# A change to a kernel

A Trainium2 kernel in raw Bass for eight cores. Each change is traced through the code before it is run; then its result is given, and at the end why.

## The inputs

From the reference program:

~~~python
D_MODEL = 1024
BATCH = 2
SEQ = 8192
DEPTH = 1
HEAD_DIM = 128
ATT_HEADS = 4
DILATED_PAIRS = ((128, 1), (512, 4), (2048, 16))
N_DIL_GROUPS = len(DILATED_PAIRS)
Q_W = N_DIL_GROUPS * ATT_HEADS * HEAD_DIM
KV_W = ATT_HEADS * HEAD_DIM
POOL_WINDOWS = (2, 4, 8, 16)
N_POOL_GROUPS = len(POOL_WINDOWS)
POOL_GROUP_DIM = 128
POOL_W = N_POOL_GROUPS * POOL_GROUP_DIM
MIX_W = KV_W + POOL_W
IN_W = Q_W + 2 * KV_W + POOL_W
BLOCK = 128
ROT_DIM = HEAD_DIM // 4
ROT_HALF = ROT_DIM // 2
ROPE_THETA = 500000.0
N_MEM = 256
X_HEADS = 4
X_W = X_HEADS * HEAD_DIM
D_FF = ((8 * D_MODEL // 3 + 255) // 256) * 256
EPS = 1e-6
NEG_INF = -1e30
kernel_name = "hybrid_pool_dilated_attn_block"
def setup_inputs(seed: int = 0) -> dict:
    key = jax.random.key(seed)
    ks = jax.random.split(key, 24)
    f32 = jnp.float32
    def w(k, shape, fan_in):
        return jax.random.normal(k, shape, f32) * (fan_in ** -0.5)
    def gain(k, shape):
        return 1.0 + 0.02 * jax.random.normal(k, shape, f32)
    x = jax.random.normal(ks[0], (BATCH, SEQ, D_MODEL), f32)
    mem = jax.random.normal(ks[1], (BATCH, N_MEM, D_MODEL), f32)
    offset = jax.random.randint(ks[2], (BATCH, 1), 0, 4096, dtype=jnp.int32)
    positions = jnp.arange(SEQ, dtype=jnp.int32)[None, :] + offset
    return {
        "x": x,
        "mem": mem,
        "positions": positions,
        "mix_norm_g": gain(ks[3], (DEPTH, D_MODEL)),
        "w_in": w(ks[4], (DEPTH, D_MODEL, IN_W), D_MODEL),
        "q_norm_g": gain(ks[5], (DEPTH, HEAD_DIM)),
        "k_norm_g": gain(ks[6], (DEPTH, HEAD_DIM)),
        "pool_w": w(ks[7], (DEPTH, N_POOL_GROUPS, POOL_GROUP_DIM, POOL_GROUP_DIM), POOL_GROUP_DIM),
        "pool_scale": gain(ks[8], (DEPTH, POOL_W)),
        "w_out": w(ks[9], (DEPTH, MIX_W, D_MODEL), MIX_W),
        "cross_norm_g": gain(ks[10], (DEPTH, D_MODEL)),
        "mem_norm_g": gain(ks[11], (DEPTH, D_MODEL)),
        "w_cq": w(ks[12], (DEPTH, D_MODEL, X_W), D_MODEL),
        "w_ckv": w(ks[13], (DEPTH, D_MODEL, 2 * X_W), D_MODEL),
        "cq_norm_g": gain(ks[14], (DEPTH, HEAD_DIM)),
        "ck_norm_g": gain(ks[15], (DEPTH, HEAD_DIM)),
        "w_co": w(ks[16], (DEPTH, X_W, D_MODEL), X_W),
        "ffn_norm_g": gain(ks[17], (DEPTH, D_MODEL)),
        "w_gate_up": w(ks[18], (DEPTH, D_MODEL, 2 * D_FF), D_MODEL),
        "w_down": w(ks[19], (DEPTH, D_FF, D_MODEL), D_FF),
    }
~~~

## The kernel

This version passes the check below. Parts that the changes do not touch are left out, as marked.

~~~python
import contextlib
import numpy as np
import concourse.bass as bass
import concourse.mybir as mybir
from concourse.bass_utils import run_bass_kernel_spmd
F32 = mybir.dt.float32
BF16 = mybir.dt.bfloat16
I32 = mybir.dt.int32
AF = mybir.ActivationFunctionType
ALU = mybir.AluOpType
N_CORES = 8
TOK = 2048
HALO = 2048
D = 1024
# ... lines 15 to 20 left out
C_QG, C_KG = 36, 37
NCOL = 38
SC = float(128.0 ** -0.5)
EPSV = 1e-6
# ... lines 25 to 27 left out
UNITS = [(_T, "k") for _T in range(4)] + [(_T, "v") for _T in range(4)]
for _T in range(4, 32):
    if _T < 16:
        UNITS += [(_T, "k"), (_T, "v")]
    else:
        UNITS += [(_T, "v"), (_T, "q0"), (_T, "q1"), (_T, "q2"), (_T, "k")]
        if _T == 16:
            UNITS += [(15, "u"), (16, "u")]
        elif _T < 28:
            UNITS += [(_T, "u")]
        elif _T == 31:
            UNITS += [(t, "u") for t in range(28, 32)]
NU = len(UNITS)
# ... lines 41 to 46 stand in the diff
    PAIRS += [(_T, ("k",))] if _T < 16 else [(_T, ("q0", "q1")), (_T, ("q2", "k"))]
PAIR = numbered(PAIRS)
PAIR_OF = {(T, ws[-1]): (T, ws) for T, ws in PAIRS}
SLOTS = NU + 5
# ... lines 51 to 74 left out
    return 2 + sum(1 for v in NORM_SLOT.values() if v < k)
def gu_buffer(j):
    return {0: 0, 1: 2}.get(j, 1 - j % 2)
def gu_loads(j):
# ... lines 79 to 84 stand in the diff
    return T % 8 if T < 16 else T % 4
def v_stores(i, T=32):
    return 16 * sum(1 for t in range(T) if v_buffer(t) == i)
def turned_lag(T):
    return 6 if T < 31 else 5
def last_reader_of_x(T):
    return max(n for (t, _), n in UNIT.items() if t == T)
def scaled_counts(n):
    return (2 * (n + 1), 2 * (n + 1), 0) if n < 4 else (2 * (n + 1), 8 + n - 3, n - 3)
def build_program():
# ... lines 95 to 97 left out
    xn_d = dt("xn", [16, 128, 1024], F32)
# ... lines 99 to 118 left out
    with es:
        arena = es.enter_context(nc.sbuf_tensor("arena", [128, ARENA_BYTES // 4], F32))
        psall = es.enter_context(nc.psum_tensor("psall", [128, 8 * 512], F32))
        psb = [psall[:, i * 512:(i + 1) * 512] for i in range(8)]
# ... lines 123 to 133 left out
        def ap2(v, p0, npart, col0, dims):
            pstride = v.ap[0][0]
            return bass.AP(v.tensor, v.offset + p0 * pstride + col0, [[pstride, npart]] + [list(d) for d in dims])
        cols = view(0, NCOL, F32)
        ident = view(256, 128, BF16)
# ... lines 139 to 149 left out
        QT = [[view(SLAB[h] + 8 * KB + g * 4 * KB, 2048, BF16) for g in range(3)] for h in range(4)]
        wch = [view(108 * KB + c * 8 * KB, 4096, BF16) for c in range(6)]
        xb = view(156 * KB, 3 * 4096, BF16)
        xrow = [view(172 * KB + i * 4 * KB, 1024, F32) for i in range(2)]
        Z = 181 * KB + 256
        qs = [view(Z + i * 2 * KB, 1024, BF16) for i in range(3)]
        rt1 = [view(Z + 6 * KB + i * 2 * KB, 256, F32) for i in range(2)]
        rt2 = [view(Z + 7 * KB + i * 2 * KB, 256, F32) for i in range(2)]
        vst = [view(Z + 10 * KB + i * KB, 512, BF16) for i in range(4)]
        ust = [view(Z + 14 * KB + i * KB, 512, BF16) for i in range(3)]
        vst += [view(Z + (14 + i) * KB, 512, BF16) for i in range(4)]
        dst = [view(Z + 17 * KB + i * KB, 512, BF16) for i in range(2)]
        sqb1 = [view(Z + 19 * KB + i * KB, 512, BF16) for i in range(2)]
# ... lines 163 to 213 left out
        def col(i):
            return cols[:, i:i + 1]
        def xs(T, kc):
            return xb[:, x_place(T) + kc * 128:x_place(T) + kc * 128 + 128]
        S0, RR, EP, SQ, RQ = 0, 32, 64, 96, 160
        def st(base, i, n=1):
            return stat[:, base + i:base + i + n]
# ... lines 221 to 223 left out
        l_row = [sem(f"l_row{i}") for i in range(2)]
        l_wst = [sem(f"l_wst{i}") for i in range(4)]
        l_cols, l_tab, l_gain, l_ident = [sem("l_" + n) for n in ("cols", "tab", "gain", "ident")]
# ... lines 227 to 237 left out
        s_unit, s_gram, s_tr, s_conv, s_pmm = [sem("s_" + n) for n in ("unit", "gram", "tr", "conv", "pmm")]
        s_wA, s_wD, s_wP = [sem("s_w" + n) for n in "ADP"]
        s_init, s_ang, s_trig, s_poolw = [sem("s_" + n) for n in ("init", "ang", "trig", "poolw")]
        s_ms = sem("s_ms")
        s_s0, s_ep, s_rrl, s_rr = [sem("s_" + n) for n in ("s0", "ep", "rrl", "rr")]
        s_sq, s_red, s_rql, s_rq, s_qs, s_rope, s_ropet = [sem("s_" + n) for n in ("sq", "red", "rql", "rq", "qs", "rope", "ropet")]
        s_vst, s_ust, s_dst, s_pooled = [sem("s_" + n) for n in ("vst", "ust", "dst", "pooled")]
        s_trA, s_trD = sem("s_trA"), sem("s_trD")
        s_S, s_exp, s_pt, s_pv, s_rdl, s_rd, s_fin = [sem("s_" + n) for n in ("S", "exp", "pt", "pv", "rdl", "rd", "fin")]
# ... lines 247 to 253 left out
        def s_items(h, r4, g):
# ... lines 255 to 273 left out
            else:
                for k in [1, 3, 5, 7, 9, 11, 13, 15, 2, 4, 6, 8, 10, 12, 14, 0, 16]:
# ... lines 276 to 279 left out
                    elif k == 0:
                        pc = 512 + 448
                    elif k == 16:
# ... lines 283 to 286 left out
                    out.append((pc, 4 * n, kt[:, c0:c0 + 128],
                                ap2(QT[h][0], 0, 128, r4 * 128 + i0, [[512, 4], [1, n]]),
                                v1[vi][:, k * 128:(k + 1) * 128], (i0, [[128, 4], [1, n]])))
            return out
        def den_items(pt, g):
            if g == 2:
                return [(ap2(pt, 0, 128, hf * 128, [[256, 4], [1, 128]]), 0, [[1, 512]]) for hf in range(2)]
# ... lines 294 to 298 left out
        GU = [(half, fg, fl, t2) for half in range(2) for fg in range(11)
              for fl, t2 in ([(0, 0), (1, 0), (0, 1), (1, 1)] if fg == 0 else [(0, 0), (0, 1), (1, 0), (1, 1)])]
        DN = [(half, og, ol, t2) for half in range(2) for og in range(4) for ol in range(2) for t2 in range(2)]
        def pe_program(pe):
# ... lines 303 to 311 stand in the diff
                        pe.wait_ge(s_ust, UU[(T5, what5)])
                    else:
                        pe.wait_ge(s_qs, QK[(T5, what5)])
                pe.wait_ge(l_x[X_OF[T]], 16)
                n0 = 2 * W_ORDER.index(c)
                new = UNITS.index(next(u for u in UNITS if u[1] == what)) == s
                for kc in range(8):
# ... lines 319 to 323 left out
                    elif new and kc % 4 == 0:
# ... lines 325 to 328 left out
                    ins = pe.matmul(psb[bank], lhsT=xs(T, kc), rhs=wch[c][:, kc * 512:(kc + 1) * 512],
                                    start=kc == 0, stop=kc == 7)
                ins.then_inc(s_unit, 1)
            def gram(T):
                pe.wait_ge(l_x[X_OF[T]], 16)
                if T > 0:
                    pe.wait_ge(s_s0, T)
                for kc in range(8):
                    ins = pe.matmul(psb[7][:, 0:128], lhsT=xs(T, kc), rhs=xs(T, kc), start=kc == 0, stop=kc == 7)
                ins.then_inc(s_gram, 1)
            def turn(p):
                T, whats = PAIRS[p]
# ... lines 341 to 349 stand in the diff
                ins.then_inc(s_tr, 1)
            def conv(T):
                first = T == 16
                if first:
                    pe.wait_ge(l_bm, 16)
# ... lines 355 to 367 stand in the diff
                    b0 = (512 if first else 0) + g * 128
                    pe.matmul(bank[:, g * 128:(g + 1) * 128], lhsT=un[:, g * 128:(g + 1) * 128], rhs=Bm[:, b0:b0 + 128],
                              start=True, stop=False)
                    ins = pe.matmul(ap2(bank, 0, 128, g * 128, [[8, 16]]), lhsT=up[:, g * 128:(g + 1) * 128],
                                    rhs=Bedge[:, g * 16:(g + 1) * 16], start=False, stop=not first)
                    if first:
                        ins = pe.matmul(ap2(bank, 0, 128, g * 128, [[8, 16]]), lhsT=un[:, g * 128:(g + 1) * 128],
                                        rhs=Bedge[:, 64 + g * 16:64 + (g + 1) * 16], start=False, stop=True)
                ins.then_inc(s_conv, 1)
            def pmm(T):
# ... lines 378 to 380 left out
                for g in range(4):
                    ins = pe.matmul(psb[pool_bank(T)][:, g * 128:(g + 1) * 128], lhsT=poolw[:, g * 128:(g + 1) * 128],
                                    rhs=dst[T % 2][:, g * 128:(g + 1) * 128], start=True, stop=True)
                ins.then_inc(s_pmm, 1)
            def slot_rest(s):
                for back in (5, 3, 2):
                    if not 0 <= s - back < NU:
                        continue
                    u = UNITS[s - back]
                    if back == 5 and u in PAIR_OF:
                        turn(PAIR[PAIR_OF[u]] - 1)
                    if back == 3 and u[1] == "u" and u[0] >= 16:
                        pmm(u[0])
                    if back == 2 and u[1] == "u" and u[0] >= 16:
                        conv(u[0])
            seen = -1
            for s in range(NU):
# ... lines 398 to 404 stand in the diff
            def S_stage(u):
                h, r4, g = ATT[u]
                b0 = 2 * (u % 2)
                if u >= 2:
                    pe.wait_ge(s_exp, u - 1)
                if u == 0:
                    pe.wait_ge(s_vst, 32)
                    pe.wait_ge(s_qs, len(QK))
# ... lines 413 to 419 stand in the diff
                ins.then_inc(s_S, 1)
            def PV_stage(u):
                h, r4, g = ATT[u]
# ... lines 423 to 428 left out
                if g == 2 and c >= 2:
                    pe.wait_ge(s_fin, c - 1)
# ... lines 431 to 434 left out
                for n_, (pc, n, _, _, vt, (oc, od)) in enumerate(its):
                    pe.matmul(ap2(psb[nb_], 0, 128, oc, od), lhsT=vt, rhs=pt[:, pc:pc + n],
                              start=first and n_ == 0, stop=g == 0 and n_ == len(its) - 1)
                dens = den_items(pt, g)
                for n_, (mv, oc, od) in enumerate(dens):
                    ins = pe.matmul(ap2(psb[db_], 0, 128, oc, od), lhsT=ones, rhs=mv, start=first and n_ == 0,
                                    stop=g == 0 and n_ == len(dens) - 1)
                ins.then_inc(s_pv, 1)
# ... lines 443 to 449 left out
            def sum_bank(u):
                x = SUM[u] - 1
                if x < 2:
                    pe.wait_ge(s_exp, NA)
                else:
                    pe.wait_ge(s_sum, x - 1)
# ... lines 456 to 463 stand in the diff
                    src = attnT[:, kc * TOK + tb * 512: kc * TOK + tb * 512 + 512] if kc < 4 else \
                        pooled[:, (kc - 4) * TOK + tb * 512:(kc - 4) * TOK + tb * 512 + 512]
                    ins = pe.matmul(bank, lhsT=wout[:, kc * 1024 + oc * 128: kc * 1024 + oc * 128 + 128], rhs=src,
                                    start=kc == 0, stop=kc == 7)
                ins.then_inc(s_op, 1)
            def cross_out(tb, oc):
                bank = sum_bank(("c", tb, oc))
# ... lines 471 to 474 left out
                for kc in range(4):
                    ins = pe.matmul(bank, lhsT=wco[:, kc * 1024 + oc * 128: kc * 1024 + oc * 128 + 128],
                                    rhs=oc_[tb % 2][:, kc * 512:(kc + 1) * 512], start=kc == 0, stop=kc == 3)
                ins.then_inc(s_co, 1)
            def norm_sums(name, dens, n=512):
                i = NORM[name]
                bank = psb[6] if name == ("f", 3) else psb[7]
                if name == "mem":
                    pe.wait_ge(s_fin, 16)
# ... lines 484 to 489 left out
                for kc in range(8):
                    pe.wait_ge(s_nsq, 8 * i + kc + 1)
                    pe.matmul(bank[:, 0:n], lhsT=ones, rhs=rsq[kc][:, 0:n], start=kc == 0, stop=kc == 7).then_inc(s_nmm, 1)
            def mem_key(hh):
# ... lines 494 to 497 left out
                for kc in range(8):
                    if hh == 0 and kc % 4 == 0:
                        pe.wait_ge(l_wckv[kc // 4], 16)
                    ins = pe.matmul(psb[2 + hh % 2][:, 0:256], lhsT=wckv[:, kc * 1024 + hh * 128: kc * 1024 + hh * 128 + 128],
                                    rhs=memn[:, kc * 256:(kc + 1) * 256], start=kc == 0, stop=kc == 7)
                ins.then_inc(s_mk, 1)
# ... lines 504 to 508 left out
            def mem_value(mt):
                for kc in range(8):
                    ins = pe.matmul(psb[4 + mt], lhsT=memn[:, kc * 256 + mt * 128: kc * 256 + mt * 128 + 128],
                                    rhs=wckv[:, kc * 1024 + 512: kc * 1024 + 1024], start=kc == 0, stop=kc == 7)
                ins.then_inc(s_mv, 1)
            def query(k):
# ... lines 515 to 522 left out
                for kc in range(8):
                    ins = pe.matmul(psb[2 + k % 2], lhsT=wcq[:, kc * 512 + hh * 128: kc * 512 + hh * 128 + 128],
                                    rhs=hn[tb % 2][:, kc * 512:(kc + 1) * 512], start=kc == 0, stop=kc == 7)
                ins.then_inc(s_cq, 1)
# ... lines 527 to 596 left out
            for half in range(2):
                for n, (hf, fg, fl, t2) in enumerate(GU):
                    if hf != half:
                        continue
                    if fl == 0 and t2 == 0:
                        pe.wait_ge(l_wgu[gu_buffer(11 * half + fg)], 16 * gu_loads(11 * half + fg))
# ... lines 603 to 606 left out
                    if fg == 0 and fl == 0:
                        pe.wait_ge(s_nrm, 8 * (NORM[("f", 2 * half + t2)] + 1))
# ... lines 609 to 611 left out
                    for kc in range(8):
                        ins = pe.matmul(psb[2 + (2 * n) % 4], lhsT=w[:, kc * 512 + fl * 128: kc * 512 + fl * 128 + 128],
                                        rhs=hnh[:, kc * 1024 + t2 * 512: kc * 1024 + t2 * 512 + 512], start=kc == 0, stop=kc == 7)
                    ins.then_inc(s_g, 1)
# ... lines 616 to 621 left out
                    for kc in range(8):
                        ins = pe.matmul(psb[3 + (2 * n) % 4], lhsT=w[:, kc * 512 + 256 + fl * 128: kc * 512 + 256 + fl * 128 + 128],
                                        rhs=hnh[:, kc * 1024 + t2 * 512: kc * 1024 + t2 * 512 + 512], start=kc == 0, stop=kc == 7)
                    ins.then_inc(s_u, 1)
# ... lines 626 to 632 left out
                for on, (hf, og, ol, t2) in enumerate(DN):
# ... lines 634 to 638 left out
                    if on % 16 == 0:
                        pe.wait_ge(s_act, 44 * (half + 1))
# ... lines 641 to 644 left out
                    for f in range(22):
                        ins = pe.matmul(psb[on % 2], lhsT=wdn[m % 2][:, f * 256 + ol * 128: f * 256 + ol * 128 + 128],
                                        rhs=actv[f][:, t2 * 512:(t2 + 1) * 512], start=f == 0, stop=f == 21)
                    ins.then_inc(s_dn, 1)
        def turned_wait(pe, p):
            T, whats = PAIRS[p]
            if T < 16:
                pe.wait_ge(s_trD, p + 1)
            elif whats[0] == "q0":
                pe.wait_ge(s_trD, T + 1)
            else:
                pe.wait_ge(s_trA, T - 15)
        def act_program(act):
# ... lines 658 to 661 left out
            act.activation(out=ap2(SS, 0, 128, 16, ss3), in_=a3, func=AF.Sin)
            act.activation(out=ap2(SS, 0, 128, 0, ss3), in_=a3, func=AF.Sin, scale=-1.0)
            act.wait_ge(s_ang, 2)
            act.activation(out=cosT, in_=ang2, func=AF.Sin).then_inc(s_trig, 1)
            def scale_w(n, ks):
# ... lines 667 to 669 left out
                for k in ks:
                    kc = hf * 4 + k
                    act.activation(out=wch[c][:, kc * 512:(kc + 1) * 512], in_=wst[n % 4][:, k * 512:(k + 1) * 512],
                                   func=AF.Copy, scale=col(C_MIX + kc)).then_inc(s_wA, 1)
# ... lines 674 to 681 left out
                    act.wait_ge(s_wP, nP)
                act.dma_start(out=wst[n % 4], in_=w_in_d[c, hf]).then_inc(l_wst[n % 4], 16)
            def row_rms(T):
                i = T % 4
# ... lines 686 to 711 stand in the diff
                act.wait_ge(s_red, QK[(T, whats[-1])])
                act.wait_ge(s_ep, T + 1)
                act.activation(out=a, in_=st(SQ, (p % 4) * 8, 4 * len(whats)), func=AF.Ln, bias=st(EP, T % 4)).then_inc(s_rql, 1)
                act.wait_ge(s_rql, p + 1)
                act.activation(out=a, in_=a, func=AF.Exp, scale=-0.5).then_inc(s_rq, 1)
            def turned(p):
# ... lines 718 to 721 left out
                pb = psb[6].bitcast(BF16)
                act.activation(out=ap2(QT[0][2], 0, 128, 8 * (T - 16), [[10 * KB, 4], [128, 16], [1, 8]]),
                               in_=ap2(pb, 0, 128, 0, [[128, 4], [1, 16], [16, 8]]), func=AF.Copy, scale=col(C_QG))
                act.activation(out=ap2(KT[0], 0, 128, T * 128, [[10 * KB, 4], [1, 128]]),
                               in_=ap2(pb, 0, 128, 512, [[128, 4], [1, 128]]), func=AF.Copy, scale=col(C_KG)).then_inc(s_trA, 1)
            def evict(u):
                T, what = u
                act.wait_ge(s_unit, UNIT[u])
                act.wait_ge(s_rr, T + 1)
# ... lines 731 to 744 stand in the diff
                if T >= 18:
                    act.wait_ge(s_pmm, T - 17)
                if T == 16:
                    act.wait_ge(l_vst[7], 32)
                act.activation(out=dst[T % 2], in_=psb[pool_bank(T)], func=AF.Copy).then_inc(s_dst, 1)
            def pool_out(T):
# ... lines 751 to 754 left out
                act.activation(out=ap2(pooled, 0, 128, (T - 16) * 8, [[2048, 4], [128, 16], [1, 8]]),
                               in_=ap2(psb[pool_bank(T)], 0, 128, 0, [[128, 4], [8, 16], [1, 8]]), func=AF.Copy).then_inc(s_pooled, 1)
            def unit_at(s):
                return UNITS[s] if 0 <= s < NU else None
            def slot_rest(s):
                u = unit_at(s - 1)
                if u is not None and u[1] in "uv":
                    evict(u)
                elif u is not None:
                    square(u)
                for back in (6, 5):
                    w = unit_at(s - back)
                    if w in PAIR_OF and back == turned_lag(w[0]):
                        turned(PAIR[PAIR_OF[w]] - 1)
                for late, lag in ((0, 4), (1, 3)):
                    w = unit_at(s - lag)
                    if w is not None and w[1] == "u" and w[0] >= 16 and (w[0] >= 28) == bool(late):
                        pool_out(w[0])
                for late, lag in ((0, 3), (1, 2)):
                    w = unit_at(s - lag)
                    if w is not None and w[1] == "u" and w[0] >= 16 and (w[0] >= 28) == bool(late):
                        pool_in(w[0])
                if u in PAIR_OF:
                    inverse(PAIR[PAIR_OF[u]] - 1)
            seen = -1
            for s in range(NU):
                T = max(t for t, _ in UNITS[:s + 1])
# ... lines 782 to 789 stand in the diff
                if UNITS[s] == (3, "k"):
                    scale_w(2, (1, 3))
                    scale_w(3, (1, 3))
                if UNITS[s][1] == "k" and T in (4, 5):
                    load_w(2 * T - 4)
                    load_w(2 * T - 3)
                if UNITS[s][1] == "k" and T in (9, 10, 11, 12):
                    load_w(T - 1)
                if s + 1 < NU and UNITS[s][1] == "v" and T < 16:
                    if T in W_SCALED:
                        scale_w(W_SCALED[T], (0, 2))
            def den_inverse(c):
                if c == 0:
                    act.wait_ge(s_unit, NU)
                if c >= 2:
                    act.wait_ge(s_fin, c - 1)
# ... lines 806 to 808 left out
                act.activation(out=rdt[c % 2], in_=rdt[c % 2], func=AF.Exp, scale=-1.0).then_inc(s_rd, 1)
            for u in range(NA):
                if u < 5:
                    slot_rest(NU + u)
                if u < 4:
                    act.wait_ge(s_unit, NU)
# ... lines 815 to 818 left out
                act.activation(out=Pt[u % 4], in_=psall[:, b0 * 512:(b0 + 2) * 512], func=AF.Exp,
                               scale=float(128.0 ** 0.5)).then_inc(s_exp, 1)
# ... lines 821 to 823 left out
            def norm_root(name, n=512):
                i = NORM[name]
                bank = psb[6] if name == ("f", 3) else psb[7]
# ... lines 827 to 830 left out
                if i == 1:
                    act.wait_ge(s_fin, 16)
                act.wait_ge(s_nmm, 8 * (i + 1))
                act.activation(out=rsd[i % 2][:, 0:n], in_=bank[:, 0:n], func=AF.Ln, bias=col(C_EPS), scale=1.0 / D).then_inc(s_rsl, 1)
                act.wait_ge(s_rsl, i + 1)
                act.activation(out=rsd[i % 2][:, 0:n], in_=rsd[i % 2][:, 0:n], func=AF.Exp, scale=-0.5).then_inc(s_rsd, 1)
            def mem_key(hh):
# ... lines 838 to 840 left out
                act.activation(out=msq[hh % 2], in_=psb[2 + hh % 2][:, 0:256], func=AF.Square).then_inc(s_mksq, 1)
            def mem_root(hh):
# ... lines 843 to 845 left out
                act.activation(out=msd[hh % 2], in_=psb[6][:, 0:256], func=AF.Ln, bias=col(C_EPS), scale=1.0 / 128).then_inc(s_mkl, 1)
                act.wait_ge(s_mkl, hh + 1)
                act.activation(out=msd[hh % 2], in_=msd[hh % 2], func=AF.Exp, scale=-0.5).then_inc(s_mkr, 1)
            def den_root(k):
# ... lines 850 to 854 left out
                act.activation(out=rdn[k % 2], in_=rdn[k % 2], func=AF.Exp, scale=-1.0).then_inc(s_crd, 1)
            def query_square(k):
# ... lines 857 to 861 left out
                act.activation(out=sqb[k % 2], in_=psb[2 + k % 2], func=AF.Square).then_inc(s_cqsq, 1)
            def query_root(k):
# ... lines 864 to 866 left out
                act.activation(out=sdr[k % 2], in_=psb[6], func=AF.Ln, bias=col(C_EPS), scale=1.0 / 128).then_inc(s_cql, 1)
                act.wait_ge(s_cql, k + 1)
                act.activation(out=sdr[k % 2], in_=sdr[k % 2], func=AF.Exp, scale=-0.5).then_inc(s_cqr, 1)
# ... lines 870 to 885 left out
            for mt in range(2):
                act.wait_ge(s_mv, mt + 1)
                act.activation(out=vc[:, mt * 512:(mt + 1) * 512], in_=psb[4 + mt], func=AF.Copy).then_inc(s_vc, 1)
# ... lines 889 to 912 left out
        def dve_program(dve):
            dve.memset(ones, 1.0).then_inc(s_init, 1)
            dve.wait_ge(l_cols, 16)
            dve.memset(cols[:, C_EPS:C_EPS + 1], EPSV).then_inc(s_init, 1)
            dve.memset(cols[0:32, C_QG:C_KG + 1], 1.0).then_inc(s_init, 1)
# ... lines 918 to 920 left out
            def chain(ins):
                steps[0] += 1
                ins.then_inc(s_angd, 1)
# ... lines 924 to 941 left out
            def scale_w(n, ks):
                c, hf = W_ORDER[n // 2], n % 2
                dve.wait_ge(l_wst[n % 4], 16 * (n // 4 + 1))
                for k in ks:
                    kc = hf * 4 + k
                    dve.tensor_scalar(out=wch[c][:, kc * 512:(kc + 1) * 512], in0=wst[n % 4][:, k * 512:(k + 1) * 512],
                                      scalar1=col(C_MIX + kc), scalar2=None, op0=ALU.mult).then_inc(s_wD, 1)
# ... lines 949 to 952 left out
            def row_sum(T):
                i = T % 4
                if T == 0:
                    dve.wait_ge(l_ident, 16)
                if T >= 4:
# ... lines 958 to 971 stand in the diff
                T, what = u
                pair = next(p for p in PAIRS if p[0] == T and what in p[1])
                p, j = PAIR[pair] - 1, pair[1].index(what)
                dve.wait_ge(s_sq, n)
                if p >= 4:
                    dve.wait_ge(s_rql, p - 3)
                dve.tensor_reduce(out=st(SQ, (p % 4) * 8 + j * 4, 4), in_=sqb1[(n - 1) % 2].rearrange("p (h d) -> p h d", h=4),
                                  axis=mybir.AxisListType.X, op=ALU.add).then_inc(s_red, 1)
            def normed(p):
                T, whats = PAIRS[p]
                dve.wait_ge(s_rq, p + 1)
# ... lines 983 to 989 stand in the diff
            def turned(p):
# ... lines 991 to 997 stand in the diff
                    dve.wait_ge(s_wA, 24)
                    dve.wait_ge(s_wD, 16)
                    dve.wait_ge(s_wP, 8)
                dve.wait_ge(s_tr, p + 1)
                if T < 16:
                    dve.tensor_scalar(out=ap2(KT[0], 0, 128, T * 128, [[10 * KB, 4], [1, 128]]),
                                      in0=ap2(pb, 0, 128, 0, [[128, 4], [1, 128]]), scalar1=col(C_KG), scalar2=None,
                                      op0=ALU.mult).then_inc(s_trD, 1)
                else:
                    for g in range(2):
                        ins = dve.tensor_scalar(out=ap2(QT[0][g], 0, 128, 8 * (T - 16), [[10 * KB, 4], [128, 16], [1, 8]]),
                                                in0=ap2(pb, 0, 128, g * 512, [[128, 4], [1, 16], [16, 8]]), scalar1=col(C_QG),
                                                scalar2=None, op0=ALU.mult)
                    ins.then_inc(s_trD, 1)
            def slot_rest(s):
                if 2 <= s < NU + 2 and UNITS[s - 2] in PAIR_OF:
                    normed(PAIR[PAIR_OF[UNITS[s - 2]]] - 1)
                if 1 <= s < NU + 1 and UNITS[s - 1][1] not in "uv":
                    reduce(UNITS[s - 1])
                for back in (6, 5):
                    if 0 <= s - back < NU and UNITS[s - back] in PAIR_OF and back == turned_lag(UNITS[s - back][0]):
                        turned(PAIR[PAIR_OF[UNITS[s - back]]] - 1)
            seen = -1
            for s in range(NU):
                T = max(t for t, _ in UNITS[:s + 1])
# ... lines 1023 to 1026 left out
                if UNITS[s] == (3, "k"):
                    scale_w(2, (0, 2))
                    scale_w(3, (0, 2))
                if UNITS[s][1] == "v" and T < 16:
# ... lines 1031 to 1054 left out
            def finish(c):
                h, r4 = c // 4, c % 4
                if c == 0:
                    dve.wait_ge(s_unit, NU)
                dve.wait_ge(s_rd, c + 1)
                dve.tensor_tensor(out=attnT[:, h * 2048 + r4 * 512:h * 2048 + (r4 + 1) * 512], in0=psb[4 + c % 2], in1=rdt[c % 2],
                                  op=ALU.mult).then_inc(s_fin, 1)
# ... lines 1062 to 1157 left out
            def down(on):
                half, og, ol, t2 = DN[on]
# ... lines 1160 to 1185 left out
        def pool_program(pool):
            def wload(out, in_, s):
                pool.dma_start(out=out, in_=in_, max_dma_last_dim=4096).then_inc(s, 16)
            def load_x(i):
                T0, n = X_LOADS[i]
                o = xb[:, x_place(T0):x_place(T0) + n * 1024].rearrange("p (t c) -> p t c", t=n)
                if 12 <= T0 < 22:
                    pool.wait_ge(s_unit, max(last_reader_of_x(t) for t in range(T0 - 12, T0 - 12 + n)))
                elif T0 >= 22:
                    pool.wait_ge(s_unit, max(last_reader_of_x(t) for t in (T0 - 6, T0 - 5)))
# ... lines 1196 to 1202 left out
            def scale_w(n, ks):
# ... lines 1204 to 1206 left out
                for k in ks:
                    kc = hf * 4 + k
                    pool.tensor_scalar(out=wch[c][:, kc * 512:(kc + 1) * 512], in0=wst[n % 4][:, k * 512:(k + 1) * 512],
                                       scalar1=col(C_MIX + kc), scalar2=None, op0=ALU.mult).then_inc(s_wP, 1)
            def rope(p):
# ... lines 1212 to 1226 left out
                pool.tensor_tensor(out=ap2(tg, 0, 128, 0, wide), in0=ap2(q_, 0, 128, 0, heads), in1=gain, op=ALU.mult).then_inc(s_ropet, 1)
# ... lines 1228 to 1230 left out
                pool.tensor_tensor(out=ap2(t1, 0, 128, 0, t3), in0=ap2(tg, 0, 128, 0, t3), in1=cc, op=ALU.mult).then_inc(s_ropet, 1)
                pool.tensor_tensor(out=ap2(t2, 0, 128, 0, t3), in0=swp, in1=sn, op=ALU.mult).then_inc(s_ropet, 1)
                pool.wait_ge(s_ropet, 3 * p + 3)
                pool.tensor_tensor(out=src, in0=ap2(t1, 0, 128, 0, t3), in1=ap2(t2, 0, 128, 0, t3), op=ALU.add).then_inc(s_rope, 1)
# ... lines 1235 to 1259 left out
            pool.wait_ge(s_unit, NU)
# ... lines 1261 to 1329 left out
            for half in range(2):
                for j in range(11 * half if half else 4, 11 * half + 11):
                    load_gu(j)
                for m in range(4 * half if half else 2, 4 * half + 4):
                    load_dn(m)
        def sp_program(sp):
            def load_w(n):
                c, hf = W_ORDER[n // 2], n % 2
                sp.dma_start(out=wst[n % 4], in_=w_in_d[c, hf]).then_inc(l_wst[n % 4], 16)
            def store_v(T):
                sp.wait_ge(s_vst, T + 1)
# ... lines 1341 to 1351 stand in the diff
            load_w(1)
            sp.wait_ge(l_x[1], 16)
            load_w(2)
            load_w(3)
# ... lines 1356 to 1363 stand in the diff
                if T == 8:
                    sp.wait_ge(s_ang, 2)
                    sp.dma_start(out=psc, in_=psc_d).then_inc(l_psc, 16)
                    sp.dma_start(out=pwf, in_=pw_d).then_inc(l_pwf, 16)
            def load_v(h):
                i = h % 2
                vd = v_dram[h]
                if h == 0:
# ... lines 1372 to 1378 stand in the diff
                    sp.wait_ge(s_unit, NU)
                if h >= 2:
                    sp.wait_ge(s_pv, 12 * (h - 1))
                sp.dma_start(out=v16[i].rearrange("p (a c) -> p a c", a=2),
                             in_=vd.rearrange("(a p r) d -> p a (r d)", a=2, r=16)).then_inc(l_v16[i], 16)
                sp.dma_start(out=v4[i].rearrange("p (a c) -> p a c", a=5),
                             in_=vd[1536:4096].rearrange("(a p r) d -> p a (r d)", a=5, r=4)).then_inc(l_v4[i], 16)
                sp.dma_start(out=v1[i].rearrange("p (a c) -> p a c", a=17),
                             in_=vd[1920:4096].rearrange("(a p) d -> p a d", a=17)).then_inc(l_v1[i], 16)
            def load_h(tb):
                sp.wait_ge(s_S, 12 * min(tb + 2, 4))
                sp.dma_start(out=hT[:, tb * 4096:(tb + 1) * 4096], in_=xr_d[tb]).then_inc(l_h[tb], 16)
# ... lines 1391 to 1396 left out
            sp.wait_ge(s_pv, 36)
            sp.dma_start(out=memf, in_=mem_d).then_inc(l_memf, 16)
            load_h(2)
            load_h(3)
            for on, (half, og, ol, t2) in enumerate(DN):
                oc, tb = og * 2 + ol, half * 2 + t2
                sp.wait_ge(s_ost, on + 1)
                sp.dma_start(out=outT_v[:, oc, tb * 512:(tb + 1) * 512], in_=ost[on % 3]).then_inc(l_ost[on % 3], 16)
            for i in range(3):
                sp.wait_ge(l_ost[i], 16 * len(range(i, 32, 3)))
# ... lines 1407 to 1432 left out
def _tables(first):
# ... lines 1434 to 1438 left out
    for g, w in enumerate((2, 4, 8, 16)):
# ... lines 1440 to 1448 left out
        back = np.arange(96, 128)[:, None] - 128
# ... lines 1450 to 1481 left out
def kernel(x, mem, positions, mix_norm_g, w_in, q_norm_g, k_norm_g, pool_w, pool_scale, w_out,
# ... lines 1483 to 1487 left out
    B, S, _ = x.shape
# ... lines 1489 to 1554 left out
~~~

## The check

Each version is built for the chip and then run in the instruction-level simulator with its race detector on. The run must end, and the outputs must be finite and agree with the reference within bounds. A version can fail by a data race, a semaphore race, a deadlock, NaN or inf, wrong values, a read of memory that it has not written, or a refusal by the build. The simulator fills memory that was never written with NaN and refuses most reads of bytes that still belong to an earlier tile.

## Change 1, to the kernel above

~~~diff
--- before.py
+++ after.py
@@ -41,6 +41,11 @@
 UNIT = numbered(UNITS)
 QK = numbered([u for u in UNITS if u[1] not in "uv"])
 UU = numbered([u for u in UNITS if u[1] == "u"])
+EARLY = UNITS.index((16, "v"))
+def unit_bank(s):
+    return s % 5 if s < EARLY else (2, 3, 4, 0, 1, 5)[(s - EARLY) % 6]
+def bank_before(s):
+    return max((r for r in range(s) if unit_bank(r) == unit_bank(s)), default=None)
 PAIRS = []
 W_SCALED = {8: 4, 9: 5, 10: 6, 11: 7, 12: 8, 13: 9, 14: 10, 15: 11}
 for _T in range(32):
@@ -79,6 +84,8 @@
     return sum(1 for i in range(j + 1) if gu_buffer(i) == gu_buffer(j))
 def x_place(T):
     return 4096 * ((T // 4 + 2) % 3) + 1024 * (T % 4) if T < 16 else 2048 * ((T // 2 - 8) % 3) + 1024 * (T % 2)
+def turn_bank(p):
+    return 5 + p % 2 if p < 16 else 6
 def pool_bank(T):
     return {30: 4, 31: 5}.get(T, 7)
 def v_buffer(T):
@@ -303,9 +310,12 @@
             def unit(s):
                 T, what = UNITS[s]
                 c = W_COL[what]
-                bank = s % 6
-                if s >= 6:
-                    T5, what5 = UNITS[s - 6]
+                bank = unit_bank(s)
+                back = bank_before(s)
+                if bank == 5 and back is None:
+                    turned_wait(pe, 14)
+                if back is not None:
+                    T5, what5 = UNITS[back]
                     if what5 == "v":
                         pe.wait_ge(s_vst, T5 + 1)
                     elif what5 == "u":
@@ -341,9 +351,11 @@
                 if p == 0:
                     pe.wait_ge(l_ident, 16)
                 pe.wait_ge(s_rope, p + 1)
-                if p >= 1:
+                if 2 <= p < 16:
+                    turned_wait(pe, p - 2)
+                elif p >= 16:
                     turned_wait(pe, p - 1)
-                pb = psb[6].bitcast(BF16)
+                pb = psb[turn_bank(p)].bitcast(BF16)
                 nh = 4 * len(whats)
                 for h in range(nh):
                     ins = pe.transpose(out=pb[:, h * 128:(h + 1) * 128], in_=qs[p % 3][:, h * 128:(h + 1) * 128], identity=ident)
@@ -355,13 +367,11 @@
                     pe.wait_ge(l_edge, 16)
                 pe.wait_ge(s_ust, UU[(T, "u")])
                 if first:
-                    pe.wait_ge(s_s0, 16)
+                    pe.wait_ge(s_s0, 17)
                 elif T < 30:
                     pe.wait_ge(s_pooled, T - 16)
                 elif T == 30:
                     pe.wait_ge(s_qs, len(QK))
-                else:
-                    pe.wait_ge(s_ust, UU[(28, "u")])
                 bank = psb[pool_bank(T)]
                 un, up = ust[T % 3], ust[(T - 1) % 3]
                 for g in range(4):
@@ -398,7 +408,7 @@
                 T = max(t for t, _ in UNITS[:s + 1])
                 if T > seen:
                     seen = T
-                    if T < 16:
+                    if T < 17:
                         gram(T)
                 unit(s)
                 slot_rest(s)
@@ -413,7 +423,7 @@
                     pe.wait_ge(s_trA, 16)
                     pe.wait_ge(s_trD, 32)
                 if u <= 1:
-                    pe.wait_ge(s_ust, UU[(30 + u, "u")])
+                    pe.wait_ge(s_ust, UU[(29 + 2 * u, "u")])
                 for (pc, n, kst, qmv, _, _) in s_items(h, r4, g):
                     b = b0 + pc // 512
                     ins = pe.matmul(psb[b][:, pc % 512: pc % 512 + n], lhsT=kst, rhs=qmv, start=True, stop=True)
@@ -456,8 +466,8 @@
                 return psb[x % 2]
             def out_unit(tb, oc):
                 bank = sum_bank(("o", tb, oc))
-                if tb == 0 and oc == 0:
-                    pe.wait_ge(s_fin, 16)
+                if oc == 0:
+                    pe.wait_ge(s_fin, 13 + tb)
                 for kc in range(8):
                     if tb == 0 and oc == 0 and kc % 4 == 0:
                         pe.wait_ge(l_wout[kc // 4], 16)
@@ -686,26 +696,26 @@
                 if T >= 4:
                     act.wait_ge(s_vst, T - 3)
                 act.wait_ge(s_init, 3)
-                if T < 16:
+                if T < 17:
                     act.wait_ge(s_s0, T + 1)
                 else:
-                    act.wait_ge(s_ms, T - 15)
+                    act.wait_ge(s_ms, T - 16)
                 act.activation(out=st(RR, i), in_=st(S0, i), func=AF.Ln, bias=col(C_EPS),
-                               scale=1.0 if T < 16 else 1.0 / D).then_inc(s_rrl, 1)
+                               scale=1.0 if T < 17 else 1.0 / D).then_inc(s_rrl, 1)
                 act.wait_ge(s_rrl, T + 1)
                 act.activation(out=st(RR, i), in_=st(RR, i), func=AF.Exp, scale=-0.5).then_inc(s_rr, 1)
             def row_square(T):
                 i = T % 4
-                act.wait_ge(l_row[T % 2], 16 * ((T - 16) // 2 + 1))
+                act.wait_ge(l_row[(T + 1) % 2], 16 * ((T - 17) // 2 + 1))
                 act.wait_ge(s_ep, T - 3)
                 act.wait_ge(s_rrl, T - 3)
-                act.activation(out=xrow[T % 2], in_=xrow[T % 2], func=AF.Square, accum_out=st(S0, i)).then_inc(s_ms, 1)
+                act.activation(out=xrow[(T + 1) % 2], in_=xrow[(T + 1) % 2], func=AF.Square, accum_out=st(S0, i)).then_inc(s_ms, 1)
             def square(u):
                 n = QK[u]
                 act.wait_ge(s_unit, UNIT[u])
                 if n > 2:
                     act.wait_ge(s_red, n - 2)
-                act.activation(out=sqb1[(n - 1) % 2], in_=psb[(UNIT[u] - 1) % 6], func=AF.Square).then_inc(s_sq, 1)
+                act.activation(out=sqb1[(n - 1) % 2], in_=psb[unit_bank(UNIT[u] - 1)], func=AF.Square).then_inc(s_sq, 1)
             def inverse(p):
                 T, whats = PAIRS[p]
                 a = st(RQ, (p % 4) * 8, 4 * len(whats))
@@ -731,14 +741,14 @@
                 if what == "v":
                     if T >= 8:
                         act.wait_ge(l_vst[v_buffer(T)], v_stores(v_buffer(T), T))
-                    act.activation(out=vst[v_buffer(T)], in_=psb[(UNIT[u] - 1) % 6], func=AF.Copy,
+                    act.activation(out=vst[v_buffer(T)], in_=psb[unit_bank(UNIT[u] - 1)], func=AF.Copy,
                                    scale=st(RR, T % 4)).then_inc(s_vst, 1)
                 else:
                     if T >= 18:
                         act.wait_ge(s_conv, min(T - 17, 16))
                     if T < 18:
                         act.wait_ge(l_vst[4 + T % 3], 32)
-                    act.activation(out=ust[T % 3], in_=psb[(UNIT[u] - 1) % 6], func=AF.Copy,
+                    act.activation(out=ust[T % 3], in_=psb[unit_bank(UNIT[u] - 1)], func=AF.Copy,
                                    scale=st(RR, T % 4)).then_inc(s_ust, 1)
             def pool_in(T):
                 act.wait_ge(s_conv, T - 15)
@@ -782,8 +792,6 @@
                 slot_rest(s)
                 if T > seen:
                     seen = T
-                    if T == 16:
-                        row_square(16)
                     row_rms(T)
                 if UNITS[s][1] == "q0" and 17 <= T < 31 or UNITS[s] == (16, "u"):
                     row_square(T + 1)
@@ -958,14 +966,14 @@
                     dve.wait_ge(s_rr, T - 3)
                     whats = ("k",) if T - 4 < 16 else ("q2", "k")
                     dve.wait_ge(s_rq, PAIR[(T - 4, whats)])
-                if T < 16:
+                if T < 17:
                     dve.wait_ge(s_gram, T + 1)
                     dve.scalar_tensor_tensor(out=junkD, in0=psb[7][:, 0:128], scalar=1.0 / D, in1=ident, op0=ALU.mult, op1=ALU.mult,
                                              accum_out=st(S0, i)).then_inc(s_s0, 1)
                     dve.wait_ge(s_s0, T + 1)
                 else:
-                    dve.wait_ge(s_ms, T - 15)
-                dve.tensor_scalar(out=st(EP, i), in0=st(S0, i), scalar1=128 * EPSV if T < 16 else 128 * EPSV / D, scalar2=128 * EPSV * EPSV,
+                    dve.wait_ge(s_ms, T - 16)
+                dve.tensor_scalar(out=st(EP, i), in0=st(S0, i), scalar1=128 * EPSV if T < 17 else 128 * EPSV / D, scalar2=128 * EPSV * EPSV,
                                   op0=ALU.mult, op1=ALU.add).then_inc(s_ep, 1)
             def reduce(u):
                 n = QK[u]
@@ -983,7 +991,7 @@
                 if p >= 3:
                     dve.wait_ge(s_tr, p - 2)
                 for j, what in enumerate(whats):
-                    bank = (UNIT[(T, what)] - 1) % 6
+                    bank = unit_bank(UNIT[(T, what)] - 1)
                     dve.tensor_tensor(out=ap2(qs[p % 3], 0, 128, j * 512, [[128, 4], [1, 128]]),
                                       in0=ap2(psb[bank], 0, 128, 0, [[128, 4], [1, 128]]),
                                       in1=ap2(stat, 0, 128, RQ + (p % 4) * 8 + j * 4, [[1, 4], [0, 128]]), op=ALU.mult).then_inc(s_qs, 1)
@@ -991,7 +999,7 @@
                 T, whats = PAIRS[p]
                 if whats[0] == "q2":
                     return
-                pb = psb[6].bitcast(BF16)
+                pb = psb[turn_bank(p)].bitcast(BF16)
                 if p == 0:
                     dve.wait_ge(s_init, 3)
                 if p == 16:
@@ -1341,11 +1349,11 @@
                 sp.dma_start(out=v_dram[:, T * 128:(T + 1) * 128, :].rearrange("h t d -> t h d"),
                              in_=vst[v_buffer(T)].rearrange("p (h d) -> p h d", h=4)).then_inc(l_vst[v_buffer(T)], 16)
             def load_row(T):
-                if T < 18:
-                    sp.wait_ge(s_unit, last_reader_of_x(13 if T == 16 else 15))
+                if T < 19:
+                    sp.wait_ge(s_unit, last_reader_of_x(13 if T == 17 else 15))
                 else:
-                    sp.wait_ge(s_ms, T - 17)
-                sp.dma_start(out=xrow[T % 2], in_=xn_d[T - 16]).then_inc(l_row[T % 2], 16)
+                    sp.wait_ge(s_ms, T - 18)
+                sp.dma_start(out=xrow[(T + 1) % 2], in_=xn_d[T - 16]).then_inc(l_row[(T + 1) % 2], 16)
             sp.dma_start(out=tab, in_=tab_d).then_inc(l_tab, 16)
             sp.dma_start(out=cols, in_=cols_d).then_inc(l_cols, 16)
             load_w(0)
@@ -1356,8 +1364,6 @@
             for T in range(32):
                 store_v(T)
                 if T == 14:
-                    load_row(16)
-                if T == 16:
                     load_row(17)
                 if 16 <= T < 30:
                     load_row(T + 2)
@@ -1372,7 +1378,7 @@
                     for b in range(8):
                         sp.wait_ge(l_vst[b], v_stores(b))
                 if h == 0:
-                    sp.wait_ge(s_ms, 16)
+                    sp.wait_ge(s_ms, 15)
                 if h <= 1:
                     sp.wait_ge(s_unit, max(last_reader_of_x(t) for t in range(20, 28)))
                 if h == 1:
~~~

### Trace

1. Hunks in order.
   - `unit_bank`, `bank_before`: projection banks become s%5 before EARLY, then a permuted cycle of six.
   - `turn_bank`: banks 5 and 6 alternate for p < 16, then bank 6.
   - `unit`: waits on the bank's previous unit, plus `turned_wait(pe, 14)` at the first use of bank 5.
   - `turn`: waits for p-2 when 2 <= p < 16.
   - `conv`: `s_s0` 17; the T=31 wait on (28,"u") is removed.
   - `gram`: a 17th run, for T=16.
   - `S_stage`: waits on (29,"u") and (31,"u").
   - `out_unit`: `s_fin` 13+tb at each oc=0.
   - Row statistics: T=16 moves to the gram; `s_ms` counts shift by one; `xrow`/`l_row` parity flips.
   - `load_row(16)` removed; `load_v` waits `s_ms` 15.

2. EARLY by hand. T=0..3 k then v give 8 units (s 0..7); T=4..15 give 24 (s 8..31). So (16,"v") is s=32 and EARLY=32. T=16 runs v,q0,q1,q2,k at 32..36, then (15,u) 37, (16,u) 38. T=17..27 take 6 each: 39..104. T=28..30 take 5 each: 105..119. T=31 has v,q0,q1,q2,k at 120..124 and u28..u31 at 125..128. NU=129.

3. Bank continuity. Early s=27..31 use banks 2,3,4,0,1. From s=32 the order is 2,3,4,0,1,5, so s=32 follows 27 in bank 2 and s=36 follows 31 in bank 1. Each has a `bank_before`. s=37 has bank 5 and back None, so it takes `turned_wait(pe, 14)`. From s=38 the previous user is s-6: bank 2, back 32. Early s=5 has back 0.

4. Does waiting on `s_vst >= T5+1` or `s_qs >= QK` cover every reader of the bank? For k/q, the `square` read precedes `normed` through `s_sq`, `s_red`, `s_rq`, and `s_qs` is last. For early k units the PE waits a unit one slot closer. At s, PE waits on s-5, and `normed` for a unit at s' runs at DVE slot s'+2. PE unit s'+5 therefore needs DVE slot s'+2, which needs ACT `inverse` at s'+1. In a paired (q2,k), q2 is normed only at k's slot +2: q0 at 33 is normed with q1 at slot 36, needing unit 34; reuse is s=39. q2 at 35 with k at 36: slot 38; reuse 41. No cycle there.

5. Transpose banks. Pairs p=0..15 are one per T; bank 5 for odd p, 6 for even. `turn(p)` for p>=2 waits `s_trD >= p-1`, which is `turned` of p-2, the last reader of that bank. p=16 uses bank 6 and waits `turned_wait(15)`, `s_trD >= 16`; that count, in order, covers p=14. Is the p=15 read in bank 5 before unit s=37? The unit waits only `turned_wait(pe, 14)`, i.e. `s_trD >= 15`, so p=13 (bank 5) and p=14 are evicted, but pair 15 also uses 5+15%2 = 6. Bank 5 is for p even: 5+0=5, 5+1=6. So p even is bank 5, odd is bank 6. The last bank-5 user is p=14, and `s_trD >= 15` closes it. p=16 in bank 6 follows p=15 by `s_trD >= 16`.

6. Is p=14's `turn` issued on PE before s=37? (14,"k") is s=28, turned on PE in slot 33; DVE `turned` follows at slot 34. (15,"k") is s=30, slot 35, also in order. So neither deadlock nor a later write to bank 5 by p=14 remains. `turn(15)` at PE slot 35 waits p-2=13, bank 6, DVE slot 32. ACT's `turned` uses `psb[6]` and serves only T>=16 q2 pairs, p>=17, bank 6. Consistent.

7. `qs[p % 3]` reuse: `normed` waits `s_tr >= p-2`, unchanged.

8. Gram 16. PE issues `gram(16)` at s=32, waiting `l_x[X_OF[16]]` and `s_s0 >= 16`. x(16) sits at x_place 0, and T=12..21 loads wait for readers of T-12: tile 4's last reader is early. x_place(16): 2048*(0%3)=0; tiles 4..7 occupy 4096*((1+2)%3)=0. T=16 replaces tile 4, and `load_x` waits on `last_reader_of_x(T0-12)`, a unit count which follows `gram(4)` in PE order. Does that reading also cover gram 16 before x(16) is replaced? Tile 22 at place 0 waits on readers of 16 and 17, issued after `gram(16)`. Closed.

9. Bank 7: `gram(16)` writes, DVE reads into `s_s0` 17, `conv(16)` waits 17. `conv(16)` runs at slot 40 (unit 38 +2). DVE `row_sum(16)` comes at its slot 32. Closed.

10. Statistics scaling. The gram diagonal weighted 1/D gives the mean square, so scale 1.0 for T<17 matches in `row_rms` and `row_sum`. `st(S0, 0)` for T=16 is rewritten after DVE's waits `s_rr >= T-3` at T>=4. `row_square(17)` issues at (16,"u"), waits `l_row[0] >= 16`; `s_ms` becomes 1, and `row_rms(17)` waits `s_ms >= 1`. T=31 needs 15; ACT makes row_square 17 at (16,u) and 18..31 from q0 of 17..30: 15 increments. `load_v` waits 15. Closed.

11. Rows. `load_row(17)` goes to slot 0 with index (17+1)%2=0, awaited at 16*1; T=18 slot 1, 16*1; T=19 slot 0, 16*2, and `load_row(19)` waits `s_ms >= 1`, i.e. square 17. `load_row(18)` is issued at T=16, `load_row(31)` at T=29. `load_row(17)` waits `last_reader_of_x(13)`: slot 0 overlays 172 KB, which is xb+16 KB = element 8192, tiles 12..15 being at 4096*((3+2)%3)=8192. Row 0 spans 4 KB, tiles 12,13; row 1 tiles 14,15. Tile 15's last reader is (15,u) at s=37, count 38. Tile 13's is 27. Both are consistent with flipped slots. SP's T=14 `store_v` precedes. At T=16 SP blocks on unit 38 before later stores; store 17 is not needed until vst reuse at T=20 or so. `ust` waits on `l_vst[4+T%3]` concern v stores through T=14, already issued.

12. Is xrow 0 clear of later x tiles? x_place for T>=16 reaches at most 4096+1024 elements of start, below 8192. Closed.

13. Tail banks. (s-32)%6 for 120..128: 88%6=4 gives 1,5,2,3,4 for v,q0,q1,q2,k, then u28=0, u29=1, u30=5, u31=2. `conv(30)` in bank 4 waits `s_qs` = all, which covers k at s=124. `conv(31)` in bank 5: previous user u30 at s=127 is read by ACT's `evict`. The removed wait was for u28 in old bank 5. `conv(31)` waits `s_ust >= UU[(31,"u")]`, and ACT evicts u30 earlier in order. Closed.

14. S stage: u=0 uses banks 0 and 1: last users u28 and u29, waited by (29,u). u=1 uses 2 and 3: u31 and q2, waited by (31,u) and `s_qs` all. PV banks 4.. : psb[4+c%2] for c=0 and 1, after pools 30/31 in banks 4/5; the PV waits are left out, but pooling banks are unchanged. Bank 5's earlier u30 is before `conv(31)`. Den banks 6,7 are likewise unchanged: bank 6 closes by `s_trA`/`s_trD` at u=0.

15. PE order at u=0: is `s_ust >= (29,u)` or (31,u) reachable? ACT evicts u31 at slot 129, its `slot_rest(NU+0)` in u=0 before its exp wait. The remaining PE `slot_rest` calls lie in unseen lines. `evict` of u31 waits `s_conv >= min(14,16)=14`, i.e. conv 29, issued at PE slot 128. `conv(29)` waits `s_pooled >= 13`, i.e. pool_out(28): u28 at s=125, late lag 3 → ACT slot 128, needing `pmm(28)` at PE slot 128, after conv back 2 order: back 3 first. Closed.

16. `out_unit`: `finish(c)` writes attnT at h*2048 + r4*512, so token block r4=tb of head 3 comes at c=12+tb, `s_fin` 13+tb. Block tb reads kc<4 columns h*2048+tb*512: needs c=tb,4+tb,8+tb,12+tb. Counts match. The wait for all 16 also ordered bank use: out banks psb[x%2] are 0/1, guarded by `s_exp >= NA`. Bank 7 norm for "mem" keeps its `s_fin` 16 wait. If other buffers written after `out_unit` overlay attention storage, PE's own later consumers pass a wait for `s_fin` 16 first; the DVE sum consumers are left out.

17. Could that 13 wait hide a race on output sums? `s_op` readers write residual tiles hT, loaded by `load_h`. attnT blocks still being written are disjoint columns from those read. PE reading attnT block 0 while DVE writes block 1 is disjoint memory.

18. Early-phase deadlock check: unit s needs s-5's eviction, for a v unit one slot after it on ACT. (3,k) at s=3 and (0,v) at 4 use 3 and 4; s=5 needs `s_qs` of (0,k). That needs `row_sum(0)` EP and inverse at ACT slot 1, normed at DVE slot 2. The ACT loop at s=3 also runs `scale_w(2,(1,3))`, which depends only on loads. `inverse(0)` needs `s_ep >= 1` and `s_red`, both from DVE by slot 1. No cycle appears.

19. Weighing. The riskiest new access is the first projection into bank 5 at s=37 after transposes; `turned_wait(pe, 14)` with the even-p mapping closes it. The removed u28 wait and the thinner `s_fin` wait also close. The unseen PV and PE-tail lines are the residual risk. The forecast is a pass.

Verdict before the run: it passes the check (chance of passing: 80 in 100).

### Result

The version passed the check. It also gave the right result on a Trainium2 chip.

## Why change 1 passed

A near version failed with a data race:

~~~text
PsumBankConflict: PSUM bank conflict (core 0): DVE READ(psall) and the earlier PE WRITE(psall) both use PSUM bank 6, partitions 0-31, and nothing orders them: the earlier instruction is PE instruction #96 and engine DVE is only synchronized with PE instructions through #84.
Prior Instruction I-175 :  PE Matmult out=[dt.bfloat16@psall_set+7040:[[8192, 128], [1, 128]]] in=[dt.bfloat16@arena_set+128:[[105984, 128], [1, 128]], dt.bfloat16@arena_set+94208:[[105984, 128], [1, 128]]] start_tensor_calc=True stop_tensor_calc=True is_transpose=True tile_size=(128, 128) tile_position=(0, 0)  update:S[s_tr]++1
[cut]
~~~

From that version to this one (the hunks that bear on the fault; 6 others are left out):

~~~diff
--- before.py
+++ after.py
@@ -42,4 +42,9 @@
 QK = numbered([u for u in UNITS if u[1] not in "uv"])
 UU = numbered([u for u in UNITS if u[1] == "u"])
+EARLY = UNITS.index((16, "v"))
+def unit_bank(s):
+    return s % 5 if s < EARLY else (2, 3, 4, 0, 1, 5)[(s - EARLY) % 6]
+def bank_before(s):
+    return max((r for r in range(s) if unit_bank(r) == unit_bank(s)), default=None)
 PAIRS = []
 W_SCALED = {8: 4, 9: 5, 10: 6, 11: 7, 12: 8, 13: 9, 14: 10, 15: 11}
@@ -80,4 +85,6 @@
 def x_place(T):
     return 4096 * ((T // 4 + 2) % 3) + 1024 * (T % 4) if T < 16 else 2048 * ((T // 2 - 8) % 3) + 1024 * (T % 2)
+def turn_bank(p):
+    return 5 + p % 2 if p < 16 else 6
 def pool_bank(T):
     return {30: 4, 31: 5}.get(T, 7)
@@ -304,7 +311,10 @@
                 T, what = UNITS[s]
                 c = W_COL[what]
-                bank = s % 6
-                if s >= 6:
-                    T5, what5 = UNITS[s - 6]
+                bank = unit_bank(s)
+                back = bank_before(s)
+                if bank == 5 and back is None:
+                    turned_wait(pe, 14)
+                if back is not None:
+                    T5, what5 = UNITS[back]
                     if what5 == "v":
                         pe.wait_ge(s_vst, T5 + 1)
@@ -342,13 +352,12 @@
                     pe.wait_ge(l_ident, 16)
                 pe.wait_ge(s_rope, p + 1)
-                if 2 <= p <= 16:
+                if 2 <= p < 16:
                     turned_wait(pe, p - 2)
-                if p >= 16:
+                elif p >= 16:
                     turned_wait(pe, p - 1)
-                pb = psb[6].bitcast(BF16)
-                half = 512 * (p % 2) if p < 16 else 0
+                pb = psb[turn_bank(p)].bitcast(BF16)
                 nh = 4 * len(whats)
                 for h in range(nh):
-                    ins = pe.transpose(out=pb[:, half + h * 128:half + (h + 1) * 128], in_=qs[p % 3][:, h * 128:(h + 1) * 128], identity=ident)
+                    ins = pe.transpose(out=pb[:, h * 128:(h + 1) * 128], in_=qs[p % 3][:, h * 128:(h + 1) * 128], identity=ident)
                 ins.then_inc(s_tr, 1)
             def conv(T):
@@ -993,5 +1000,5 @@
                 if whats[0] == "q2":
                     return
-                pb = psb[6].bitcast(BF16)
+                pb = psb[turn_bank(p)].bitcast(BF16)
                 if p == 0:
                     dve.wait_ge(s_init, 3)
@@ -1003,5 +1010,5 @@
                 if T < 16:
                     dve.tensor_scalar(out=ap2(KT[0], 0, 128, T * 128, [[10 * KB, 4], [1, 128]]),
-                                      in0=ap2(pb, 0, 128, 512 * (p % 2), [[128, 4], [1, 128]]), scalar1=col(C_KG), scalar2=None,
+                                      in0=ap2(pb, 0, 128, 0, [[128, 4], [1, 128]]), scalar1=col(C_KG), scalar2=None,
                                       op0=ALU.mult).then_inc(s_trD, 1)
                 else:
~~~

The easiest place to break is the early transposes, now allowed to run one pair ahead. `turn(p)` for 2 <= p < 16 waits only for pair p-2, so PE may write pair p while DVE still reads pair p-1. `return 5 + p % 2 if p < 16 else 6` keeps those two in different banks. `unit_bank` frees bank 5 until s=37, where `turned_wait(pe, 14)` waits for the last even pair.

The near version split bank 6 into halves with `half = 512 * (p % 2)`. The message's write offset is 7040 bf16 elements; 7040 - 6*1024 = 896 = 512 + 3*128, the last transpose of an odd pair. Counting matmuls and transposes, grams 0..3 (32), units 0..5 (48) and `turn(0)` (4) end at #84; unit 6 (8) and `turn(1)` (4) end at #96. So DVE's read of pair 0 met PE's write of pair 1. The PSUM skill page states the rule: two engines on one bank and quadrant collide even at disjoint columns. The old kernel waited for pair p-1, which protected its single bank. For p >= 16 the code keeps that wait.

The trace in hindsight. The forecast was right. Steps 5 and 6 decided it, although step 5 first misread the mapping.
- Step 5: "Bank 5 for odd p, 6 for even" is reversed: 5+p%2 gives even p bank 5. "p=13 (bank 5)" is bank 6. The step partly corrects itself.
- Step 11: "Tile 13's is 27": (13,"v") is s=27, so its count is 28, on the same count as 38 for tile 15. "T=20 or so": buffer 1 of store 17 is next written at T=21.

Steps 9 (the DVE slot of `row_sum(16)`), 14, 15 and 17 leaned on left-out lines. The result settles those doubts for the simulator, and the chip gave the right result too.

To carry over. When a wait is loosened so a PSUM producer runs one item ahead of its reader on another engine, check that consecutive items lie in different banks, since disjoint columns of one bank still conflict, and that a freed bank's next user waits for its last reader.
